# A change to a kernel

A Trainium2 kernel in raw Bass. Each change is traced through the code before it is run; then its result is given, and at the end why.

## The inputs

From the reference program:

~~~python
D_MODEL = 1024
BATCH = 1
SEQ = 256
DEPTH = 1
GRID_W = 64
CTX_LEN = 256
NORM_EPS = 1e-6
N_MOD = 6
NA_HEADS = 16
NA_HEAD_DIM = 64
NA_WIDTH = NA_HEADS * NA_HEAD_DIM
NA_KH = 8
NA_KW = 16
ROPE_BASE = 10000.0
SSD_WIDTH = 2 * D_MODEL
SSD_HEAD_DIM = 64
SSD_HEADS = SSD_WIDTH // SSD_HEAD_DIM
SSD_GROUPS = 4
SSD_STATE = 128
SSD_CONV = 5
SSD_CHUNK = 128
SSD_XBC = SSD_WIDTH + 2 * SSD_GROUPS * SSD_STATE
N_EXPERTS = 16
EXPERT_FF = 2048
EC_CAPACITY_FACTOR = 2
IN_COLS = 3 * NA_WIDTH + SSD_WIDTH + SSD_XBC + 2 * SSD_HEADS + 2 * D_MODEL
DEPTH_2 = 2
HEAD_DIM = 64
A_HEADS = 4
A_VDIM = 2 * HEAD_DIM
B_HEADS = 8
B_BRANCHES = ((128, 1), (512, 4), (2048, 16))
B_BLOCK = 128
C_HEADS = 16
C_Q_RANK = 384
C_KV_RANK = 256
C_NOPE = 64
C_ROPE = 32
C_VDIM = 64
C_SCALE = (C_NOPE + C_ROPE) ** -0.5
IDX_HEADS = 8
IDX_DIM = 64
IDX_ROPE = 32
TOPK_MAX = 256
Q_BLOCK = 128
D_FF = 4 * D_MODEL
PLE_DIM = 256
ROPE_THETA = 10000.0
EPS = 1e-6
N_EVEN = (DEPTH_2 + 1) // 2
F32 = jnp.float32
def setup_inputs(seed=0):
    out = dict(first_inputs(seed))
    for name, value in second_inputs(seed + 1).items():
        if name != "x":
            out[name + "_2"] = value
    return out
def setup_inputs(seed=0):
    import zlib
    import numpy as np
    out = dict(_drawn_inputs(seed))
    spreads = {}
    factors = {'norm_post_ffn': 3.268,
     'na_rpb': 7.136,
     'ssd_d_skip': 4.442,
     'g_cq_2': 2.743,
     'g_ckv_2': 5.435}
    for name, (base, spread) in spreads.items():
        noise = np.random.default_rng([zlib.crc32(name.encode()), seed]).standard_normal(out[name].shape)
        drawn = base * np.exp(spread * noise) if base else spread * noise
        out[name] = jnp.asarray(drawn.astype(out[name].dtype))
    for name, factor in factors.items():
        out[name] = (out[name] * factor).astype(out[name].dtype)
    return out
~~~

## The kernel

This version passes the check below. Parts that the changes do not touch are left out, as marked.

~~~python
from contextlib import ExitStack
import numpy as np
import concourse.bass as bass
from concourse import mybir
F32 = mybir.dt.float32
F32R = mybir.dt.float32r
ALU = mybir.AluOpType
ACT = mybir.ActivationFunctionType
AX = mybir.AxisListType
P = 128
L = 256
TT = L // P
D = 1024
KT = D // P
# ... lines 15 to 19 left out
WORK = 29120
# ... lines 21 to 24 left out
NE, FF, CAP = 16, 2048, 32
A_HEADS, B_HEADS = 4, 8
C_HEADS, CQ, CKV, CROPE, CNOPE = 16, 384, 256, 32, 64
IDX_HEADS, TOPK = 8, 64
# ... lines 29 to 94 left out
def blocks(w, kt, n):
    k, c = w.shape
    return w.reshape(k // (kt * P), kt, P, c // n, n).transpose(0, 3, 2, 1, 4).reshape(k // (kt * P), c // n, P, kt * n)
def layouts(v):
# ... lines 99 to 132 left out
    for n, c0, c1, kt, width in (("qk", 0, 2 * D, KT, 256), ("v", 2 * D, z0, 4, 512), ("z", z0, x0, KT, 256), ("x", x0, bc0, KT, 256),
                                 ("bc", bc0, dt0, KT, SSD_N), ("dt", dt0, dt0 + 2 * SSD_HEADS, KT, 2 * SSD_HEADS),
                                 ("g", dt0 + 2 * SSD_HEADS, w.shape[1], KT, 256)):
# ... lines 136 to 139 left out
    for n, kt in (("gate", 2), ("up", 2), ("down", 4)):
# ... lines 141 to 143 left out
    for n, kt, width in (("mlp_in", KT, 256), ("mlp_out", 4, 512), ("ple_proj", 2, D), ("ple_gate", KT, 512)):
# ... lines 145 to 148 left out
    out["w_oab"], out["w_oc"] = blocks(a["w_out_ab_2"][0], KT, 512), blocks(a["w_out_c_2"][0], KT, 512)
    c = a["w_in_c_2"][0]
    out["w_c0"], out["w_c1"] = blocks(c[:, 0:512], 4, 512), blocks(c[:, 512:], KT, c.shape[1] - 512)
    uq = a["w_uq_2"][0].reshape(CQ, C_HEADS // 2, 2, CNOPE + CROPE)
# ... lines 153 to 159 stand in the diff
    out["w_uk"] = blocks(a["w_uk_2"][0].reshape(CKV, -1), 2, D)
    out["w_uv"] = blocks(a["w_uv_2"][0].reshape(CKV, -1), 2, D)
    return {k: np.ascontiguousarray(x) for k, x in out.items()}
def build(nc, d, out):
    es = ExitStack()
    with es:
# ... lines 166 to 174 left out
        work = sb("work", [P, WORK])
        def parts_in_work(name, shape, at):
            return nc.alloc_sbuf_tensor_at(name, shape, F32R, offset=work_at + 4 * at)
# ... lines 178 to 193 left out
        gain = sb("gain", [P, 2, KT])
# ... lines 195 to 198 left out
        bank = [es.enter_context(nc.psum_tensor(f"bank{i}", [P, 512], F32)) for i in range(8)]
# ... lines 200 to 207 left out
        ident, ones = cm("ident"), cm("ones")
# ... lines 209 to 212 left out
            def take(self, *dims):
                n = int(np.prod(dims))
                v = work[:, self.at:self.at + n]
                self.at += n
                assert self.at <= self.end, self.at
                if len(dims) == 1:
                    return v
                names = "abcde"[:len(dims)]
                return v.rearrange(f"p ({' '.join(names)}) -> p {' '.join(names)}", **dict(zip(names, dims)))
# ... lines 222 to 228 left out
        gemm_ready, gemm_freed = sem("gemm_ready"), sem("gemm_freed")
# ... lines 230 to 261 left out
        GROUP, groups = {}, 0
# ... lines 263 to 271 left out
        SPLIT = []
        def chunk(name, src, kt, n, released=None, split=False):
            if released is None:
                used[0] += 1
                released = (chunk_used, used[0])
            CHUNK[name] = len(chunks)
            NAME_OF[len(chunks)] = name
            chunks.append((src, kt, n, released))
            if split:
                assert kt * n <= SLOT // 2
                SPLIT.append(name)
# ... lines 283 to 352 left out
        chunk("cin1", d["w_c1"][0, 0], KT, CW - 512, (gemm_ready, GROUP["cin"] + 4), True)
        chunk("cin0_1", d["w_c0"][1, 0], 4, 512, (gemm_ready, GROUP["cin"] + 3), True)
        for i in range(2):
# ... lines 356 to 363 stand in the diff
            _, kt, n, _ = chunks[c]
            return ring[:, c % SLOTS, 0:kt * n].rearrange("p (t n) -> p t n", t=kt)
        hi_made, lo_made = sem("hi_made"), sem("lo_made")
        def halves_of(name, memory):
            c = CHUNK[name]
            _, kt, n, _ = chunks[c]
            return [memory[:, c % SLOTS, i * SLOT // 2:i * SLOT // 2 + kt * n] for i in range(2)]
        def split_upper(act, name):
            c = CHUNK[name]
            act.wait_ge(slot_full[c % SLOTS], slot_count(c))
            act.copy(halves_of(name, ring_parts)[1], halves_of(name, ring)[0]).then_inc(hi_made, 1)
        def split_lower(dve, name):
            lo, hi = halves_of(name, ring_parts)
            dve.wait_ge(hi_made, SPLIT.index(name) + 1)
            dve.tensor_tensor(lo, halves_of(name, ring)[0], hi, ALU.subtract).then_inc(lo_made, 1)
        PIECE = 512
        def split_lower_pool(pool, name):
            lo, hi = halves_of(name, ring_parts)
            whole = halves_of(name, ring)[0]
            _, kt, n, _ = chunks[CHUNK[name]]
            pool.wait_ge(hi_made, SPLIT.index(name) + 1)
            for c in range(0, kt * n, PIECE):
                ins = pool.tensor_tensor(lo[:, c:c + PIECE], whole[:, c:c + PIECE], hi[:, c:c + PIECE], ALU.subtract)
            ins.then_inc(lo_made, 1)
# ... lines 388 to 391 left out
        def split_chunk(pe, name):
            _, kt, n, _ = chunks[CHUNK[name]]
            pe.wait_ge(lo_made, SPLIT.index(name) + 1)
            lo, hi = (x.rearrange("p (t n) -> p t n", t=kt) for x in halves_of(name, ring_parts))
            return hi, lo
# ... lines 397 to 405 left out
        def feat_groups(pe, name, blocks, rows, t0, t1, first, n_groups, ready=None):
# ... lines 407 to 432 left out
        def feat_groups_whole(pe, name, blocks, act, t0, t1, first, n_groups):
            w = slot(name)
            wait_chunk(pe, name)
            kt = chunks[CHUNK[name]][1]
            for i in range(n_groups):
                n = first + i
                if n >= 4:
                    pe.wait_ge(gemm_freed, n - 3)
                for k in range(kt):
                    last = pe.matmul(bank[n % 4][:, 0:t1 - t0], w[:, k, (blocks + i) * P:(blocks + i + 1) * P],
                                     act[:, k, t0:t1], start=k == 0, stop=k == kt - 1)
                last.then_inc(gemm_ready, 1)
        def token_groups_whole(pe, name, act, tiles, width, first):
            w = slot(name)
            wait_chunk(pe, name)
            kt = chunks[CHUNK[name]][1]
# ... lines 449 to 480 left out
        MERGE, EXPERTS, ATTENTION, MLP, PLE, LATENT = range(6)
# ... lines 482 to 485 left out
        AFTER_N = KT * L + TT * D
# ... lines 487 to 504 left out
        def norm_dve(dve, end, t):
# ... lines 506 to 508 left out
            dve.wait_ge(norm_std, 2 * NORMED.index(end) + t + 1)
# ... lines 510 to 525 left out
        def turn_tile(pe, end, t):
            for j in range(2):
                if end in NORMED:
                    pe.wait_ge(norm_done, 4 * NORMED.index(end) + 2 * t + j + 1)
# ... lines 530 to 536 left out
        def turned_tile(dve, end, t, mul=None, parts=False, lower=None):
# ... lines 538 to 574 left out
        def gained(dve, end, tmp, t, h):
            dve.wait_ge(post_squared, 4 * POSTED.index(end) + 2 * t + h + 1)
            dve.tensor_tensor(tmp[:, 2 * t + h, :], bank[4 + 2 * t + h][:, :], grow[:, 512 * h:512 * h + 512], ALU.mult).then_inc(post_gained, 1)
        def residual(dve, end, tmp, t):
            link = stepper(dve, dve_step)
            c = 36 + 8 * t
            dve.wait_ge(post_std, 2 * POSTED.index(end) + t + 1)
            link(dve.reciprocal(small[:, c:c + 1], small[:, c - 1:c]))
            dve.wait_ge(post_gained, 4 * POSTED.index(end) + 2 * t + 2)
# ... lines 584 to 590 stand in the diff
            if end in NORMED and not together:
                norm_dve(dve, end, 0)
            gained(dve, end, tmp, 1, 0)
            if not together:
                turned_tile(dve, end, 0, mul, parts)
            gained(dve, end, tmp, 1, 1)
            residual(dve, end, tmp, 1)
            if together:
                norm_dve(dve, end, 0)
                norm_dve(dve, end, 1)
# ... lines 601 to 606 stand in the diff
        r1.take(AFTER_H)
        hT_hi = parts_in_work("hT_hi", [P, KT, 2 * L], 0)
# ... lines 609 to 623 left out
        def first_root(act, i):
            act.wait_ge(sq_done, 2 * i + 2)
            act.activation(small[:, 8 + 2 * i:10 + 2 * i], small[:, 2 * i:2 * i + 2], ACT.Sqrt, bias=epsc[:, :], scale=1.0 / D).then_inc(std_done, 1)
# ... lines 627 to 638 left out
        def upper_rows(act, i, k):
            act.activation(hT_hi[:, k, i * L:(i + 1) * L], (xT, cT)[i][:, k, :], ACT.Identity,
                           bias=(mod, modc)[i][:, k:k + 1], scale=mul1[:, i, k:k + 1]).then_inc(upper_made, 1)
        def whole_rows(dve, i, k):
            dve.tensor_scalar((x_whole, c_whole)[i][:, k, :], (xT, cT)[i][:, k, :], mul1[:, i, k:k + 1],
                              (mod, modc)[i][:, k:k + 1], ALU.mult, ALU.add).then_inc(whole_made, 1)
# ... lines 645 to 649 left out
        def ada_act(act):
# ... lines 651 to 660 left out
            act.copy(hi[:, 0:1024], whole[:, 0:1024]).then_inc(first_halves, 1)
            act.copy(hi[:, 1024:2048], whole[:, 1024:2048]).then_inc(hi_made, 1)
# ... lines 663 to 671 left out
        def take_ctx(act, g):
            act.wait_ge(tr_ready, 4 + g + 1)
            act.copy(cT[:, 2 * g:2 * g + 2, :], bank[6 + g % 2][:, :].rearrange("p (k l) -> p k l", k=2)).then_inc(ctx_taken, 1)
# ... lines 675 to 840 left out
        AHEAD, TURN = 3, 4
        SCORES = (0, 1, 2, 7)
        SOFT = 4
# ... lines 844 to 846 left out
        class Attention:
# ... lines 848 to 859 left out
            together = 2
# ... lines 861 to 884 left out
        def att_dve(dve, A, after, lam_of=None, between={}):
# ... lines 886 to 944 left out
        def unit(u):
            return u // 4, u // 2 % 2, u % 2
        def head_of(u):
            blk, qt, side = unit(u)
            return 2 * blk + side
        def head_values(A, v, PT, heads, causal, first, store, banks=(4, 5)):
            def value(pe, u):
                blk, qt, side = unit(u)
# ... lines 953 to 965 left out
            def after(dve, u):
                blk, qt, side = unit(u)
# ... lines 968 to 1008 left out
        def first_queries(pe):
            x = [t[:, :, 0:L] for t in hT]
            def add(w, b, k, i, first=False, last=False):
                return pe.matmul(bank[b][:, 0:L], w[:, k, b % 2 * P:b % 2 * P + P], x[i][:, k, :], start=first, stop=last,
                                 skip_group_check=True)
            def parts(name):
# ... lines 1015 to 1251 left out
        def na_scores_of(hf):
            def scores(pe, u, b):
                blk, qt, side = unit(u)
# ... lines 1255 to 1937 left out
        pick_g = r5.take(NE, 4, CAP)
        xgT = r5.take(NE, KT, CAP)
        assert SPARE_AT[0] + SLOT == r5.at - NE // 2 * KT * CAP == SPARE_END
        PgT = r5.take(NE, L)
# ... lines 1942 to 1953 left out
        sg = work[:, KT * L - 2 * 512:KT * L].rearrange("p (i n) -> p i n", i=2)
        hid = r5.take(2, 512)
        hidT = r5.take(2, 512)
        yo = r5.take(2, 512)
        (logits_ready, aff_max, aff_exp, aff_done, aff_code_turned, place_pick_ready, gather_ready, gather_read,
         pgt_ready, pgt_done, pgate_done, pg_zeroed, xn_rounded, xn_split) = (sem(n) for n in (
# ... lines 1960 to 1969 left out
        def round_rows(act, t):
            act.wait_ge(norm_done, 4 * NORMED.index(MERGE) + 2 * t + 2)
            act.copy(xn_hi[:, t, :], xnm[:, t, :]).then_inc(xn_rounded, 1)
        def route_act(act):
# ... lines 1974 to 1976 left out
            route_exp(act, 1)
            grow_out(act.copy, act, 1)
# ... lines 1979 to 1985 stand in the diff
            turn_tile(pe, MERGE, 1)
            logits(pe, 1)
# ... lines 1988 to 2002 left out
        def gather(pe, half, first, last):
            experts = slice(HALF * half, HALF * half + HALF)
            for k in range(first, last):
# ... lines 2006 to 2008 left out
                for t in range(TT):
                    if k == 0:
                        pe.wait_ge(place_pick_ready, 2 * half + t + 2)
# ... lines 2012 to 2015 left out
        def gathered(dve, half):
            for k in range(KT):
                dve.wait_ge(gather_ready, KT * half + k + 1)
                dve.tensor_scalar(xgT[:, HALF * (1 - half):HALF * (2 - half), k, :],
                                  bank[2 + k % 2][:, 0:HALF * CAP].rearrange("p (e c) -> p e c", e=HALF),
                                  mul2[:, k:k + 1], mod[:, 24 + k:25 + k], ALU.mult, ALU.add).then_inc(gather_read, 1)
        def turn_gates(pe):
            for g in range(8):
                if g >= 2:
                    pe.wait_ge(pgt_done, g - 1)
# ... lines 2026 to 2032 stand in the diff
            grow_pool_in(pool, 1, gdiag4)
# ... lines 2034 to 2123 left out
        def expert_pe(pe, e, e2):
# ... lines 2125 to 2128 left out
            for which, ready in ((0, gate_ready), (1, up_ready)):
                if which == 0:
                    pe.wait_ge(gate_acted, e + 1)
                else:
                    pe.wait_ge(hid_done, e + 1)
                for c in range(4):
# ... lines 2135 to 2145 left out
                    if first and k < 2:
                        gather(pe, 0, 4 + 2 * k, 6 + 2 * k)
# ... lines 2148 to 2157 stand in the diff
            pe.wait_ge(hid_copied, e + 1)
            pe.wait_ge(yo_done, e + 1)
            for n in range(4):
# ... lines 2161 to 2163 left out
                for b in range(4):
                    for half in range(2):
                        q = 2 * half + b % 2
                        last = pe.matmul(bank[3][32 * q:32 * q + 32, :], hidT[:, e2, b * P + 32 * n:b * P + 32 * n + 32],
# ... lines 2168 to 2174 stand in the diff
                    pe.matmul(bank[4 + 2 * t + half][:, :], pg[:, e2, half, t * P:(t + 1) * P], yo[:, e2, :],
                              start=False, stop=False, skip_group_check=True).then_inc(scattered, 1)
        def experts_pe(pe):
            for e in range(2):
                expert_pe(pe, e, e)
            with pe.Fori(1, NE // 2) as i:
                for e2 in range(2):
                    expert_pe(pe, 2 * i + e2, e2)
# ... lines 2183 to 2192 stand in the diff
            act.sem_inc(gate_acted, 1)
            act.sem_inc(yo_done, 1)
# ... lines 2195 to 2201 left out
        def expert_dve(dve, e, e2, at):
            dve.wait_ge(scattered, 4 * e + 4)
            dve.tensor_scalar(xg[:, e2], xgT[:, bass.ds(e + at, 1)].rearrange("p e k c -> p (e k) c"), 1.0, None, ALU.mult).then_inc(xg_staged, 1)
# ... lines 2205 to 2208 left out
            dve.wait_ge(gate_acted, e + 2)
            dve.wait_ge(up_ready, e + 1)
            dve.tensor_tensor(hid[:, e2, :], bank[1][:, :], sg[:, e2, :], ALU.mult).then_inc(hid_done, 1)
        def experts_dve(dve):
            dve.sem_inc(hid_done, 1)
# ... lines 2214 to 2217 left out
            dve.wait_ge(pgt_done, 8)
# ... lines 2219 to 2225 left out
        def expert_dve_first(dve, e):
            dve.wait_ge(scattered, 4 * e + 4)
            if e == 0:
                dve.sem_inc(xg_staged, 1)
# ... lines 2230 to 2242 stand in the diff
        hid_hi = parts_in_work("hid_hi", [P, DFF // P, L], HID)
        hid_lo = parts_in_work("hid_lo", [P, DFF // P, L], HID + DFF // P * L)
# ... lines 2245 to 2247 left out
        tmpm = xnm.rearrange("p t (h n) -> p (t h) n", h=2)
# ... lines 2249 to 2271 left out
        def take_ple(act, l, i):
            t, h = i // 2, i % 2
            act.wait_ge(pp_ready, 4 * l + i + 1)
            act.copy(ppl[:, t, 512 * h:512 * h + 512], ple_bank(i)[:, :]).then_inc(pp_taken, 1)
        def mlp_pe(pe, l):
# ... lines 2277 to 2291 left out
            hid = hid_hi, hid_lo
# ... lines 2293 to 2316 left out
        def mlp_act(act, l):
            units = units_of(l)
            split_upper(act, units[SPLIT_EARLY])
            def round_hid(m):
                act.wait_ge(hid_squared, 2 * UPS * l + m + 1)
                act.copy(hid_hi[:, m, :], hid_s[:, m % HID_BUFS, :]).then_inc(hid_rounded, 1)
            for i in range(UPS):
                for m in (2 * i, 2 * i + 1):
# ... lines 2325 to 2328 left out
                    act.copy(hid_s[:, m % HID_BUFS, :], bank[n % 4][:, L:2 * L]).then_inc(hid_crossed, 1)
                    if m >= 1:
                        round_hid(m - 1)
                split_upper(act, units[i + SPLIT_EARLY + 1])
            round_hid(2 * UPS - 1)
# ... lines 2334 to 2339 stand in the diff
            split_lower(dve, units[SPLIT_EARLY])
            def lower_hid(m):
                dve.wait_ge(hid_rounded, 2 * UPS * l + m + 1)
                dve.tensor_tensor(hid_lo[:, m, :], hid_s[:, m % HID_BUFS, :], hid_hi[:, m, :], ALU.subtract).then_inc(hid_made, 1)
            for i in range(UPS):
                for m in (2 * i, 2 * i + 1):
# ... lines 2346 to 2348 left out
                    dve.tensor_tensor(s, s, bank[n % 4][:, 0:L], ALU.add).then_inc(gemm_freed, 1)
# ... lines 2350 to 2353 left out
                split_lower(dve, units[i + SPLIT_EARLY + 1])
            lower_hid(2 * UPS - 1)
# ... lines 2356 to 2362 stand in the diff
        def load_grow(pool, i):
            pool.wait_ge(x_done, 4 * (EXPERTS, ATTENTION, MLP, LATENT)[i] + 4)
# ... lines 2365 to 2381 left out
                        turn_tile(pe, PLE, 0)
        def ple_act(act, l):
# ... lines 2384 to 2393 stand in the diff
                    act.activation(gs[:, t, 512 * h:512 * h + 512], bank[(n + 2 * t + h) % 4][:, :], ACT.Sigmoid).then_inc(gemm_freed, 1)
# ... lines 2395 to 2403 stand in the diff
                    n = GROUP[f"ple{l}"] + 2 * t + h
                    dve.wait_ge(gemm_freed, n + 1)
# ... lines 2406 to 2408 left out
                    dve.tensor_tensor(x, x, gterm[:, h, :], ALU.add).then_inc(x_done, 1)
# ... lines 2410 to 2446 left out
        def ab_proj_act(act):
            split_upper(act, "ak_0")
            for t in "ab":
# ... lines 2450 to 2454 left out
                for i in range(TT):
                    n = GROUP[t + "v"] + i
                    act.wait_ge(gemm_ready, n + 1)
                    act.copy(v_ab[t][:, i, :], bank[n % 4][:, :]).then_inc(gemm_freed, 1)
# ... lines 2459 to 2462 left out
        def ab_proj_dve(dve):
            link = stepper(dve, dve_step)
            dve.wait_ge(lo_made, SPLIT.index("ak_0"))
# ... lines 2466 to 2479 left out
            for i in range(2):
                dve.tensor_tensor_reduce(out=oA[:, i, 0:HD], in0=hv[:, 2 * i, :], in1=hv[:, 2 * i + 1, :], scale=1.0, scalar=0.0,
                                         op0=ALU.mult, op1=ALU.add, accum_out=lam[:, i:i + 1]).then_inc(lam_sub_sum, 1)
# ... lines 2483 to 2485 left out
        def ab_att_pe(pe):
            def scores_a(pe, i, b):
                u, m = i // 2, i % 2
                h, qt = u // 2, u % 2
# ... lines 2490 to 2492 left out
            def value_a(pe, u):
                h, qt = u // 2, u % 2
# ... lines 2495 to 2514 left out
            def scores_b(pe, u, b):
                blk, qt, side = unit(u)
# ... lines 2517 to 2525 left out
        def ab_att_act(act):
# ... lines 2527 to 2531 left out
            act.activation(sub[:, 1, :], sub[:, 0, :], ACT.Sqrt, bias=epsc[:, :], scale=1.0 / P).then_inc(lam_sub_root, 1)
# ... lines 2533 to 2535 left out
        def ab_att_dve(dve):
# ... lines 2537 to 2544 left out
            dve.tensor_reduce(sub[:, 0, :], oA2, AX.X, ALU.add).then_inc(lam_sub_sum, 1)
# ... lines 2546 to 2556 left out
            close_dve(dve, ATTENTION, tmp_o, pc("mlp_pre2", 0, 8), parts=True)
        ro = Region(r6.at)
# ... lines 2559 to 2572 stand in the diff
        q_c = r9.take(C_HEADS, L)
        k_c = r9.take(C_HEADS, L)
        v_c = r9.take(TT, D)
# ... lines 2576 to 2579 left out
        s_c, pr_c, PT_c = r9.take(SOFT, L), r9.take(AHEAD, L), r9.take(3, TT, L)
        stc = r9.take(12)
        tmp_c = q_c.rearrange("p h l -> p (h l)")[:, 0:2 * D].rearrange("p (j n) -> p j n", j=4)
        q_rotated, sel_done = sem("q_rotated"), sem("sel_done")
# ... lines 2584 to 2597 stand in the diff
            rows = hn_hi, cin_lo
            def cin_part(n, t, name, first, kt, width):
                w = split_chunk(pe, name)
# ... lines 2601 to 2608 left out
            cin_part(n, 0, "cin1", 0, KT, CW - 512).then_inc(gemm_ready, 1)
# ... lines 2610 to 2612 left out
            cin_part(n + 1, 0, "cin0_1", 4, 4, 512).then_inc(gemm_ready, 1)
            pe.wait_ge(gemm_freed, n - 1)
            cin_part(n + 2, 1, "cin0_0", 0, 4, 512).then_inc(chunk_used, 1)
            cin_part(n + 2, 1, "cin0_1", 4, 4, 512).then_inc(gemm_ready, 1)
            pe.wait_ge(gemm_freed, n)
# ... lines 2618 to 2629 stand in the diff
                                    k == 0, k == kt - 1)
                last.then_inc(gemm_ready, 1)
# ... lines 2632 to 2638 stand in the diff
            pe.wait_ge(ct_out, 3)
            index_queries(0)
            pe.wait_ge(c_norm, 4)
            turn_block(3)
            turn_block(4)
            pe.wait_ge(c_rot, 2)
# ... lines 2645 to 2662 stand in the diff
                n = GROUP["uv"] + i
                pe.wait_ge(gemm_freed, n - 3)
                for k in range(2):
# ... lines 2666 to 2679 stand in the diff
            rows_product(pe, "o1", oTc, lambda pe: turn_tile(pe, LATENT, 0))
            ple_products(pe, 1, LATENT)
        def c_act(act):
            link = stepper(act, act_step)
            junk = acc.rearrange("p t l -> p (t l)")
            def latent_root(t, j):
                at, n = ((0, CQ), (CQ, CKV))[j]
                act.wait_ge(gemm_freed, GROUP["cin"] + (2, 2, 3, 4)[2 * t + j])
                link(act.activation(junk[:, 0:n], cct[:, t, at:at + n], ACT.Square, accum_out=stc[:, 2 * j + t:2 * j + t + 1]))
                act.activation(stc[:, 4 + 2 * j + t:5 + 2 * j + t], stc[:, 2 * j + t:2 * j + t + 1], ACT.Sqrt, bias=epsc[:, :],
                               scale=1.0 / n).then_inc(c_std, 1)
# ... lines 2691 to 2697 stand in the diff
                w = (512, CW - 512)[c]
                act.copy(cct[:, t, 512 * c:512 * c + w], bank[n % 4][:, 0:w]).then_inc(gemm_freed, 1)
                if i == 0:
                    split_upper(act, "qi_0")
# ... lines 2702 to 2735 stand in the diff
            att_act(act, AC, AC.hooks[2])
            split_upper(act, units_of(1)[0])
            close_attention_act(act, 1, LATENT, rows_ready, [ROWS["o1"] + j + 1 for j in range(4)], tmp_c)
        def c_pool(pool):
            pool.wait_ge(lo_made, SPLIT.index(C_LOWERED[0]))
# ... lines 2741 to 2743 left out
            for h in range(C_HEADS):
                pool.wait_ge(gemm_freed, GROUP["uq"] + h + 1)
                pool.tensor_tensor(q_c[:, h, :], q_c[:, h, :], tb(("cq_even", "cq_odd")[h % 2]), ALU.mult).then_inc(q_rotated, 1)
# ... lines 2747 to 2758 stand in the diff
                    for odd in range(2):
                        p = slice(64 - 64 * odd, 128 - 64 * odd)
                        ins = dve.tensor_copy(k_c[p, odd:C_HEADS:2, :], b[p, 0:L].unsqueeze(1).broadcast_to([64, C_HEADS // 2, L]))
# ... lines 2762 to 2765 left out
                ins.then_inc(ct_out, 1)
# ... lines 2767 to 2780 left out
            def normalise_latents(t, j):
                at, n = ((0, CQ), (CQ, CKV))[j]
# ... lines 2783 to 2797 left out
            rotate_keys(1)
            link(dve.tensor_scalar(wi, cct[:, :, CW - IDX_HEADS:CW], IDX_HEADS ** -0.5 * HD ** -0.5, None, ALU.mult))
# ... lines 2800 to 2807 stand in the diff
                dve.wait_ge(gemm_ready, g + 1)
                if h == 0:
                    dve.wait_ge(gemm_freed, g)
                dve.tensor_tensor(qi[:, h, :], bank[g % 4][:, 0:L], tb("ci"), ALU.mult).then_inc(gemm_freed, 1)
            for qt in range(TT):
                w = causal_w(qt)
                a, m = acc[:, qt, 0:w], mask_of(0, qt)
                for h in range(IDX_HEADS):
                    n = IDX_HEADS * qt + h
                    dve.wait_ge(ix_relu, n + 1)
                    dve.scalar_tensor_tensor(a, relu[:, n % 2, 0:w], wi[:, qt, h:h + 1], m if h == 0 else a, ALU.mult, ALU.add).then_inc(ix_added, 1)
                    dve.wait_ge(ix_added, n + 1)
            for qt in range(TT):
# ... lines 2821 to 2823 left out
                    link(dve.max(top9, a))
                    link(dve.match_replace(a, top9, a, -3e38))
# ... lines 2826 to 2831 stand in the diff
            close_dve(dve, LATENT, tmp_c, pc("mlp_pre2", 8, 8), parts=True)
        out_in = sem("out_in")
        block = es.enter_context(nc.Block())
        @block.sync
        def _(sp):
            sp.dma_start(cc, d["cc"]).then_inc(first_in, 16)
            sp.dma_start(ident, d["cst"][:, 0:P]).then_inc(first_in, 16)
            def load(c):
                src, kt, n, _ = chunks[c]
                if c >= SLOTS and chunks[c - SLOTS] is not None:
                    sp.wait_ge(*chunks[c - SLOTS][3])
                sp.dma_start(ring[:, c % SLOTS, 0:kt * n], src).then_inc(slot_full[c % SLOTS], 16)
# ... lines 2844 to 3012 left out
~~~

## The check

Each version is built for the chip and then run in the instruction-level simulator with its race detector on. The run must end, and the outputs must be finite and agree with the reference within bounds. A version can fail by a data race, a semaphore race, a deadlock, NaN or inf, wrong values, a read of memory that it has not written, or a refusal by the build. The simulator fills memory that was never written with NaN and refuses most reads of bytes that still belong to an earlier tile.

## Change 1, to the kernel above

~~~diff
--- before.py
+++ after.py
@@ -153,7 +153,7 @@
     plain, rotated = np.arange(CNOPE), np.arange(CROPE)
     even = np.concatenate([plain, CNOPE + rotated, CNOPE + (rotated ^ 16)])
     odd = np.concatenate([CNOPE + rotated, CNOPE + (rotated ^ 16), plain])
-    out["w_uq"] = blocks(np.stack([uq[:, :, 0][:, :, even], uq[:, :, 1][:, :, odd]], 2).reshape(CQ, -1), 3, D)
+    out["w_uq"] = blocks(np.stack([uq[:, :, 0][:, :, even], uq[:, :, 1][:, :, odd]], 2).reshape(CQ, -1), 3, 512)
     qi = a["w_qi_2"][0].reshape(CQ, IDX_HEADS, 64)
     out["w_qi"] = qi[:, :, np.concatenate([rotated, rotated ^ 16, 32 + rotated, 32 + rotated])].reshape(CQ, -1)
     out["w_qi"] = blocks(out["w_qi"], 3, 512)
@@ -356,8 +356,8 @@
             chunk(f"qi_{i}", d["w_qi"][0, i], 3, 512, (gemm_ready, GROUP["qi"] + 4 * i + 4), True)
         chunk("uk", d["w_uk"][0, 0], 2, D, (gemm_ready, GROUP["uk"] + C_HEADS // 2), True)
         chunk("uv", d["w_uv"][0, 0], 2, D, (gemm_ready, GROUP["uv"] + 4), True)
-        for i in range(2):
-            chunk(f"uq{i}", d["w_uq"][0, i], 3, D, (gemm_ready, GROUP["uq"] + 8 * i + 8))
+        for i in range(4):
+            chunk(f"uq_{i}", d["w_uq"][0, i], 3, 512, (gemm_ready, GROUP["uq"] + 4 * i + 4), True)
         second_layer_chunks(1, d["w_oc"])
         def slot(name):
             c = CHUNK[name]
@@ -584,7 +584,7 @@
             for h in range(2):
                 x = x_halves[t][h]
                 dve.scalar_tensor_tensor(x, tmp[:, 2 * t + h, :], small[:, c:c + 1], x, ALU.mult, ALU.add).then_inc(x_done, 1)
-        def close_dve(dve, end, tmp, mul=None, parts=False, together=False):
+        def close_dve(dve, end, tmp, mul=None, parts=False, together=False, before_last=None):
             for h in range(2):
                 gained(dve, end, tmp, 0, h)
             residual(dve, end, tmp, 0)
@@ -601,6 +601,8 @@
                 turned_tile(dve, end, 0, mul, parts)
             elif end in NORMED:
                 norm_dve(dve, end, 1)
+            if before_last is not None:
+                before_last(dve)
             turned_tile(dve, end, 1, mul, parts)
         r1 = Region()
         AFTER_H = KT * 2 * L
@@ -1979,7 +1981,7 @@
         def turned_gates_act(act):
             for g in range(8):
                 act.wait_ge(pgt_ready, g + 1)
-                act.copy(PgT.rearrange("p e l -> p (e l)")[:, 512 * g:512 * g + 512], bank[2 + g % 2][:, :]).then_inc(pgt_done, 1)
+                act.copy(PgT.rearrange("p e l -> p (e l)")[:, 512 * g:512 * g + 512], bank[g % 2][:, :]).then_inc(pgt_done, 1)
         def route_pe(pe):
             grow_pe(pe, 1, gdiag4)
             logits_start(pe, 1)
@@ -2026,7 +2028,7 @@
                 for i in range(4):
                     e, t = 2 * g + i // 2, i % 2
                     pe.wait_ge(pgate_done, 2 * e + t + 1)
-                    last = pe.transpose(bank[2 + g % 2][:, i * P:(i + 1) * P], pick_g[:, (2 * e + t) % NE], ident)
+                    last = pe.transpose(bank[g % 2][:, i * P:(i + 1) * P], pick_g[:, (2 * e + t) % NE], ident)
                 last.then_inc(pgt_ready, 1)
         def route_pool(pool):
             pool.wait_ge(grow_ready, 2)
@@ -2148,10 +2150,7 @@
                     if first and k == 7:
                         gather(pe, 1, 0, KT)
                         pe.wait_ge(gather_read, 2 * KT)
-                        turn_gates(pe)
             pe.wait_ge(hid_done, e + 2)
-            if first:
-                pe.wait_ge(pgt_done, 8)
             for b in range(4):
                 last = pe.transpose(bank[2][:, b * P:(b + 1) * P], hid[:, e2, b * P:(b + 1) * P], ident)
             last.then_inc(hid_turned, 1)
@@ -2168,7 +2167,11 @@
                                          w[:, b, 512 * half:512 * half + 512], start=n == 0 and b < 2,
                                          stop=n == 3 and b >= 2, tile_position=(0, 32 * q))
                 last.then_inc(expert_used if n < 3 else down_ready, 1)
+                if first and n == 1:
+                    turn_gates(pe)
             pe.wait_ge(yo_done, e + 2)
+            if first:
+                pe.wait_ge(pgt_done, 8)
             pe.wait_ge(pg_staged, 2 * e + 2)
             for t in range(TT):
                 for half in range(2):
@@ -2183,10 +2186,10 @@
         def expert_act(act, e, e2):
             act.wait_ge(gate_ready, e + 1)
             act.activation(sg[:, e2, :], bank[0][:, :], ACT.Silu).then_inc(gate_acted, 1)
+            act.wait_ge(hid_turned, e + 1)
+            act.copy(hidT[:, e2, :], bank[2][:, :]).then_inc(hid_copied, 1)
             if type(e) is int and e == 0:
                 turned_gates_act(act)
-            act.wait_ge(hid_turned, e + 1)
-            act.copy(hidT[:, e2, :], bank[2][:, :]).then_inc(hid_copied, 1)
             act.wait_ge(down_ready, e + 1)
             act.copy(yo[:, e2, :], bank[3][:, :]).then_inc(yo_done, 1)
         def experts_act(act):
@@ -2230,13 +2233,13 @@
                 gathered(dve, 1)
             else:
                 dve.tensor_scalar(xg[:, e], xgT[:, HALF + e], 1.0, None, ALU.mult).then_inc(xg_staged, 1)
+            dve.wait_ge(gate_acted, e + 2)
+            dve.wait_ge(up_ready, e + 1)
+            dve.tensor_tensor(hid[:, e, :], bank[1][:, :], sg[:, e, :], ALU.mult).then_inc(hid_done, 1)
             dve.wait_ge(pgt_done, 1)
             for half in range(2):
                 p0 = 64 * half
                 dve.tensor_scalar(pg[p0:p0 + 64, e, half, :], PgT[p0:p0 + 64, e, :], 1.0, None, ALU.mult).then_inc(pg_staged, 1)
-            dve.wait_ge(gate_acted, e + 2)
-            dve.wait_ge(up_ready, e + 1)
-            dve.tensor_tensor(hid[:, e, :], bank[1][:, :], sg[:, e, :], ALU.mult).then_inc(hid_done, 1)
         tab_in, pT_in = sem("tab_in"), sem("pT_in")
         hid_crossed, hid_squared, hid_rounded, hid_made = sem("hid_crossed"), sem("hid_squared"), sem("hid_rounded"), sem("hid_made")
         HID = AFTER_N + KT * L
@@ -2334,6 +2337,9 @@
             for u in units[UPS + SPLIT_EARLY + 1:]:
                 split_upper(act, u)
             close_act(act, MLP + 3 * l, rows_ready, [ROWS[f"dn{l}"] + j + 1 for j in range(4)], tmpm)
+        def before_gates(dve):
+            split_lower(dve, "cin0_0")
+            split_lower(dve, "cin1")
         def mlp_dve(dve, l):
             units = units_of(l)
             dve.wait_ge(lo_made, SPLIT.index(units[SPLIT_EARLY]))
@@ -2356,7 +2362,7 @@
             for u in units[UPS + SPLIT_EARLY + 1:]:
                 split_lower(dve, u)
             dve.wait_ge(grow_loaded, 16 * (2 * l + 2))
-            close_dve(dve, MLP + 3 * l, tmpm)
+            close_dve(dve, MLP + 3 * l, tmpm, before_last=before_gates if l == 0 else None)
         def split_early_pool(pool, l):
             for u in units_of(l)[:SPLIT_EARLY]:
                 split_lower_pool(pool, u)
@@ -2384,10 +2390,11 @@
             n = GROUP[f"ple{l}"]
             if l == 0:
                 split_upper(act, "cin0_0")
-                split_upper(act, "cin1")
             act.wait_ge(gemm_freed, n)
             for t in range(TT):
                 for h in range(2):
+                    if l == 0 and t == 0 and h == 1:
+                        split_upper(act, "cin1")
                     if l == 0 and t == 1 and h == 1:
                         split_upper(act, "cin0_1")
                     act.wait_ge(gemm_ready, n + 2 * t + h + 1)
@@ -2395,9 +2402,6 @@
                 if l == 0:
                     norm_act(act, PLE, t)
         def ple_dve(dve, l):
-            if l == 0:
-                split_lower(dve, "cin0_0")
-                split_lower(dve, "cin1")
             link = stepper(dve, dve_step)
             for t in range(TT):
                 for h in range(2):
@@ -2559,14 +2563,14 @@
         tmp_o = ro.take(4, 512)
         r9 = Region(AFTER_N)
         cct = r9.take(TT, CW)
-        cqT = r9.take(3, L)
-        latT_hi, latT_lo = (parts_in_work(n, [P, 5, L], r9.at + 5 * L * i) for i, n in enumerate(("latT_hi", "latT_lo")))
-        oTc = work[:, r9.at:r9.at + KT * L].rearrange("p (k l) -> p k l", k=KT)
-        r9.take(2, 5, L)
         krep = r9.take(TT, P)
         kirep = r9.take(TT, P)
         rot = r9.take(2, TT, 64)
         kiT = r9.take(L)
+        assert r9.at >= AFTER_N + KT * L
+        latT_hi, latT_lo = (parts_in_work(n, [P, 5, L], r9.at + 5 * L * i) for i, n in enumerate(("latT_hi", "latT_lo")))
+        oTc = work[:, r9.at:r9.at + KT * L].rearrange("p (k l) -> p k l", k=KT)
+        r9.take(2, 5, L)
         wi = r9.take(TT, IDX_HEADS)
         qi = r9.take(IDX_HEADS, L)
         cin_lo = parts_in_work("cin_lo", [P, KT, L], r9.at)
@@ -2584,14 +2588,16 @@
         (c_std, c_norm, c_rot, ct_ready, ct_out, ix_ready, ix_relu, ix_added) = (sem(n) for n in (
              "c_std", "c_norm", "c_rot", "ct_ready", "ct_out", "ix_ready", "ix_relu", "ix_added"))
         AC = Attention(2 * C_HEADS, 1, lambda u: causal_w(unit(u)[1]), lambda u: bsel[:, unit(u)[1], 0:causal_w(unit(u)[1])], C_SCALE, lambda i: s_c[:, i % SOFT, :], pr_c,
-                       lambda u: PT_c[:, head_of(u) % 3, 0:unit(u)[1] + 1, unit(u)[1] * P:unit(u)[1] * P + P], (3, 6))
+                       lambda u: PT_c[:, head_of(u) % 3, 0:unit(u)[1] + 1, unit(u)[1] * P:unit(u)[1] * P + P], (3, 6), (1, 2, 7, 0))
         AC.together = 1
         AC.values_first = counted["values"]
         AC.hooks = head_values(AC, v_c, PT_c, C_HEADS, True, counted["values"], lambda blk: oTc[:, blk, :])
         N_TURNED = 7
-        C_PRODUCTS, C_LOWERED = ("cin0_0", "cin1", "cin0_1", "qi_0", "qi_1"), ("uk", "uv")
+        C_LOWERED = "qi_1", "uk", "uv", "uq_0", "uq_1", "uq_2"
         lat_rounded, ROUNDED_ROWS = xn_rounded, TT
         latT = latT_hi, latT_lo
+        def latent_bank(i):
+            return bank[(6, 7, 4, 5, 6, 7, 6)[i]]
         def turned_latent_input(dve, t):
             turned_tile(dve, PLE, t, pc("mix_pre2", 8, 8), True, cin_lo)
         def c_pe(pe):
@@ -2618,12 +2624,12 @@
             cin_part(n + 3, 1, "cin1", 0, KT, CW - 512).then_inc(gemm_ready, 1)
             srcs = [cct[:, :, i * P:(i + 1) * P] for i in range(5)] + [kirep, krep]
             def turn_block(i):
-                if i >= 2:
-                    pe.wait_ge(ct_out, i - 1)
+                if i >= 4:
+                    pe.wait_ge(ct_out, 5 if i == 6 else i - 3)
                 for t in range(TT):
-                    last = pe.transpose(bank[6 + i % 2][:, t * P:(t + 1) * P], srcs[i][:, t, :], ident)
+                    last = pe.transpose(latent_bank(i)[:, t * P:(t + 1) * P], srcs[i][:, t, :], ident)
                 last.then_inc(ct_ready, 1)
-            def latent_group(name, n, w, c, first, kt):
+            def latent_group(n, w, c, first, kt):
                 pe.wait_ge(gemm_freed, n - 3)
                 for k in range(kt):
                     last = product3(pe, bank[n % 4][:, 0:L], [x[:, k, c:c + P] for x in w], [x[:, first + k, :] for x in latT],
@@ -2632,7 +2638,7 @@
             def index_queries(half):
                 w = split_chunk(pe, f"qi_{half}")
                 for i in range(4):
-                    latent_group("qi", GROUP["qi"] + 4 * half + i, w, i * P, 0, 3)
+                    latent_group(GROUP["qi"] + 4 * half + i, w, i * P, 0, 3)
             pe.wait_ge(c_norm, 3)
             for i in range(3):
                 turn_block(i)
@@ -2645,18 +2651,20 @@
             turn_block(5)
             turn_block(6)
             index_queries(1)
-            pe.wait_ge(gemm_freed, GROUP["uk"])
+            pe.wait_ge(ct_out, 5)
             w = split_chunk(pe, "uk")
             for n in range(2 * IDX_HEADS):
                 qt, h = n // IDX_HEADS, n % IDX_HEADS
+                if n % 2 == 0:
+                    latent_group(GROUP["uk"] + n // 2, w, n // 2 * P, 3, 2)
                 if n == 0:
                     pe.wait_ge(ct_out, 6)
+                if n < IDX_HEADS:
+                    pe.wait_ge(gemm_freed, GROUP["qi"] + h + 1)
                 if n >= 2:
                     pe.wait_ge(ix_relu, n - 1)
                 pe.matmul(bank[4 + n % 2][:, 0:causal_w(qt)], qi[:, h, qt * P:(qt + 1) * P], kiT[:, 0:causal_w(qt)],
                           start=True, stop=True).then_inc(ix_ready, 1)
-                if n % 2:
-                    latent_group("uk", GROUP["uk"] + n // 2, w, n // 2 * P, 3, 2)
             w = split_chunk(pe, "uv")
             for i in range(4):
                 h, t = i // 2, i % 2
@@ -2666,14 +2674,18 @@
                     last = product3(pe, bank[n % 4][:, :], [x[:, 3 + k, t * P:(t + 1) * P] for x in latT],
                                     [x[:, k, 512 * h:512 * h + 512] for x in w], k == 0, k == 1)
                 last.then_inc(gemm_ready, 1)
-            for i in range(2):
-                feat_groups_whole(pe, f"uq{i}", 0, cqT, 0, L, GROUP["uq"] + 8 * i, C_HEADS // 2)
-            pe.wait_ge(gemm_freed, GROUP["uq"] + C_HEADS)
-            pe.wait_ge(q_rotated, C_HEADS)
+            for h in range(C_HEADS):
+                if h % 4 == 0:
+                    w = split_chunk(pe, f"uq_{h // 4}")
+                latent_group(GROUP["uq"] + h, w, h % 4 * P, 0, 3)
             pe.wait_ge(sel_done, 1)
             pe.wait_ge(ct_out, N_TURNED)
             def scores(pe, u, b):
                 h, qt = head_of(u), unit(u)[1]
+                if qt == 0:
+                    pe.wait_ge(q_rotated, h + 1)
+                if u < 4:
+                    pe.wait_ge(gemm_freed, GROUP["uq"] + C_HEADS - (3, 2, 2, 0)[u])
                 return pe.matmul(b[:, 0:causal_w(qt)], q_c[:, h, qt * P:(qt + 1) * P], k_c[:, h, 0:causal_w(qt)], start=True, stop=True)
             att_pe(pe, AC, scores, AC.hooks[0])
             pe.wait_ge(att_stored, (AC.values_first + C_HEADS) // 2)
@@ -2691,7 +2703,7 @@
             def round_latent(i):
                 act.wait_ge(ct_ready, i + 1)
                 gain = pc("cq", i) if i < 3 else pc("ckv", i - 3)
-                act.activation(latT_hi[:, i, :], bank[6 + i % 2][:, 0:L], ACT.Copy, scale=gain).then_inc(lat_rounded, 1)
+                act.activation(latT_hi[:, i, :], latent_bank(i)[:, 0:L], ACT.Copy, scale=gain).then_inc(lat_rounded, 1)
             for i, (c, t) in enumerate(((1, 0), (0, 0), (0, 1), (1, 1))):
                 n = GROUP["cin"] + i
                 act.wait_ge(gemm_ready, n + 1)
@@ -2702,34 +2714,40 @@
                 if i == 1:
                     latent_root(0, 0)
                     latent_root(0, 1)
-                elif i >= 2:
-                    latent_root(1, i - 2)
+                elif i == 2:
+                    latent_root(1, 0)
             for i in range(3):
                 round_latent(i)
+            latent_root(1, 1)
             split_upper(act, "qi_1")
             for i in range(3, 5):
                 round_latent(i)
-            for name in C_LOWERED:
+            for name in ("uk", "uv", "uq_0"):
                 split_upper(act, name)
-            act.wait_ge(gemm_freed, GROUP["uk"])
             for n in range(2 * IDX_HEADS):
                 w = causal_w(n // IDX_HEADS)
                 act.wait_ge(ix_ready, n + 1)
                 if n >= 2:
                     act.wait_ge(ix_added, n - 1)
                 act.activation(relu[:, n % 2, 0:w], bank[4 + n % 2][:, 0:w], ACT.Relu).then_inc(ix_relu, 1)
+                if n == 1:
+                    act.wait_ge(gemm_freed, GROUP["uk"])
                 if n % 2:
                     b = n // 2
                     g = GROUP["uk"] + b
                     act.wait_ge(gemm_ready, g + 1)
                     link(act.copy(k_c[0:64, 2 * b, :], bank[g % 4][0:64, 0:L]))
                     act.copy(k_c[64:128, 2 * b + 1, :], bank[g % 4][64:128, 0:L]).then_inc(gemm_freed, 1)
+            split_upper(act, "uq_1")
             for i in range(4):
                 h, t = i // 2, i % 2
                 n = GROUP["uv"] + i
                 act.wait_ge(gemm_ready, n + 1)
                 act.copy(v_c[:, t, 512 * h:512 * h + 512], bank[n % 4][:, :]).then_inc(gemm_freed, 1)
+            split_upper(act, "uq_2")
             for h in range(C_HEADS):
+                if h == C_HEADS // 2:
+                    split_upper(act, "uq_3")
                 n = GROUP["uq"] + h
                 act.wait_ge(gemm_ready, n + 1)
                 act.copy(q_c[:, h, :], bank[n % 4][:, 0:L]).then_inc(gemm_freed, 1)
@@ -2747,12 +2765,10 @@
         def c_dve(dve):
             link = stepper(dve, dve_step)
             def turned_block(i):
-                b = bank[6 + i % 2]
+                b = latent_bank(i)
                 dve.wait_ge(ct_ready, i + 1)
                 if i < 5:
                     gain = pc("cq", i) if i < 3 else pc("ckv", i - 3)
-                    if i == 3:
-                        dve.tensor_tensor(cqT, latT_hi[:, 0:3, :], latT_lo[:, 0:3, :], ALU.add)
                     dve.wait_ge(lat_rounded, ROUNDED_ROWS + i + 1)
                     ins = dve.scalar_tensor_tensor(latT_lo[:, i, :], b[:, 0:L], gain, latT_hi[:, i, :], ALU.mult, ALU.subtract)
                 elif i == 6:
@@ -2800,8 +2816,6 @@
             dve.wait_ge(tab_in, 48)
             for h in range(IDX_HEADS):
                 g = GROUP["qi"] + h
-                if h == 0:
-                    split_lower(dve, "qi_1")
                 if h == 4:
                     for i in range(3, N_TURNED - 1):
                         turned_block(i)
@@ -2826,6 +2840,8 @@
                 link(dve.tensor_scalar(a, a, -2e38, NEG, ALU.is_gt, ALU.mult))
                 link(dve.tensor_tensor(bsel[:, qt, 0:w], a, m, ALU.add))
             dve.sem_inc(sel_done, 1)
+            dve.wait_ge(lo_made, SPLIT.index("uq_3"))
+            split_lower(dve, "uq_3")
             turned_block(N_TURNED - 1)
             att_dve(dve, AC, AC.hooks[1])
             dve.wait_ge(grow_loaded, 48)
~~~

### Trace

1. Hunks in order.
 - `w_uq` is blocked 512 wide, and chunks `uq_0..3` replace `uq0/uq1` and are split.
 - `close_dve` gains `before_last`.
 - The gate turning moves from banks 2/3 to 0/1, and from k == 7 into the down loop at n == 1. ACT and DVE orders in expert 0 follow it.
 - `before_gates` lowers cin0_0 and cin1 inside the MLP close. ACT raises cin1 after the first sigmoid.
 - r9 drops cqT and moves latT/oTc after kiT.
 - AC receives a tuple `(1, 2, 7, 0)`, and C_LOWERED grows.
 - `latent_bank` (6,7,4,5,6,7,6) is added with new `turn_block` waits.
 - uk groups precede the index scores. uq goes through `latent_group`. Score waits become per head.
 - ACT and DVE split calls are re-placed.

2. Shapes. The w_uq columns are 8·2·128 = 2048, so four blocks of [128, 3·512]. 3·512 = 1536 elements is below uk's 2·1024 = 2048, which already meets `assert kt * n <= SLOT // 2`. Pool pieces of 512 divide 1536. In `latent_group`, `h % 4 * P` reaches 384+128 = 512. `x[:, first + k]` with first 0, kt 3 takes the three cq blocks, the same rows that cqT summed. No printed use of cqT remains.

3. Does the gate turning overwrite bank 0 or 1 too early? Before it PE passes `pe.wait_ge(hid_done, e + 2)`. With the `sem_inc(hid_done, 1)` seed, that is the DVE product of expert 0, which read bank 1 and itself waited `gate_acted, e + 2`, so ACT has read bank 0. At g = 2, `pgt_done >= 1` frees bank 0; at g = 7, `pgt_done >= 6` frees bank 1. Expert 1's gate matmuls into bank 0 come after the new `pe.wait_ge(pgt_done, 8)`. The bank 3 sums stay open meanwhile, but the transposes clear bits only in banks 0 and 1, as the Trainium skill's PSUM page gives the zero region.

4. Can expert 0 lock up? PE turns hid, ACT copies hidT, PE runs n = 0 and 1, then turn_gates. ACT is by then in `turned_gates_act`. DVE finishes hid before waiting `pgt_done, 1`, so hid_done does not depend on the gates. PgT group 0 covers experts 0 and 1, both of which DVE reads after count 1. Bank 2, now guarded without pgt_done, was last read by `gathered`, closed by `pe.wait_ge(gather_read, 2 * KT)`. The pgate_done producer is not printed. Before this change PE waited on it after gather_read 16 and before hid, and none of DVE's printed work in between increments it, so a DVE producer would already have finished.

5. Does `before_gates` close a cycle? DVE sits before `turned_tile(dve, end, 1)` waiting for hi_made of cin1. ACT raises cin1 after the sigmoid of (0,0), which needs gemm_ready n+1. That gate product reads tile 0, turned by DVE earlier. A cycle would need PE to want turned tile 1 before finishing tile 0's gates; `ple_pe` is not printed, so this stays unproved. The chunk's load is no later than before, since ACT formerly raised it earlier. hi_made order stays cin0_0, cin1, cin0_1, and DVE lowers the first two after all MLP units.

6. Latent banks. Blocks 0 to 3 use 6,7,4,5 with no wait. Block 4 on bank 6 waits ct_out 1, block 5 on bank 7 waits 2, block 6 on bank 6 waits 5 (block 4 out). DVE bumps ct_out only after `lat_rounded`, so ACT's read of the same bank is covered too. Does ct_out 5 arrive? DVE makes 4 and 5 at h == 4, after qi groups 0 to 3, which `index_queries(0)` has produced; ACT rounds blocks 3 and 4 after raising qi_1. Block 4 of that call needs turn_block(4), and block 5 needs turn_block(5), which itself waits only for c_rot and ct_out 2. It closes.

7. Is latent_root(1, 1) too late on ACT? It now follows round_latent(2), which needs ct_ready 3, which needs c_norm 3 only. c_norm 4 is asked for later. The c_std order is unchanged: (0,0), (0,1), (1,0), (1,1). DVE's order among left-out lines cannot be read.

8. Index loop by hand. n = 0: uk group 0 waits gemm_freed uk−3 (a qi free), then ct_out 6 and qi head 0 freed; score into bank 4, whose block 2 is out (`ct_out, 5`). n = 1: bank 5, block 3 out. n = 2: group 1, then ix_relu 1. n = 8: group 4 waits uk+1, which ACT gives at its n = 1 after `act.wait_ge(gemm_freed, GROUP["uk"])`. That wait keeps ACT's increments behind all eight DVE increments, so the waits `qi + h + 1` can be met by DVE alone. ACT's relu at n = 2 wants ix_added 1, which DVE gives after all qi frees. n = 15 needs ix_relu 14, with no loop back.

9. Split order. ACT raises qi_1, uk, uv, uq_0, then uq_1 after the loop, uq_2 after uv, uq_3 at h = 8: the chunk order. Pool lowers qi_1 through uq_2, starting after `lo_made >= SPLIT.index("qi_1")`, and its list loop is unprinted. DVE takes uq_3 after `wait_ge(lo_made, SPLIT.index("uq_3"))`, so counts remain ordered. PE at h = 12 waits for DVE, which has only selection ahead of it, needing ix_relu alone. ACT reaches h = 8 because PE's uq_2 weights are from Pool. Pool's rotation loop follows its lowering and asks nothing of uq_3 before h = 12.

10. Score waits. u = 0..3 wait for uq frees 13, 14, 14, 16. On banks 1, 2, 7, 0 these fit last groups 12, 13, –, 15 exactly if GROUP["uq"] mod 4 is 1. Otherwise bank 1's last group could still be being read by ACT. From cin to uq there are 4+8+8+4 = 24 groups, so the residue equals cin's; its base is left out. Bank 7's block 5 is covered by `ct_out, N_TURNED`. `q_rotated, h + 1` covers heads 0 and 1 at qt = 0, and qt = 1 reuses those heads. Whether the class takes a tenth argument is also unprinted.

11. Memory. CW is 384+256+32+64+8 = 744, on the reading that the printed widths are its columns. cct 1488 + krep 256 + kirep 256 + rot 256 + kiT 256 = 2512, above KT·L = 2048, so the assert holds. oTc lies over latT (2048 of 2560). The uq matmuls now read latT, but oTc is stored only after value matmuls, later in PE's order, and the TensorE page states that matmuls complete in program order. cin_lo slides down 768; what the PLE scratch occupies is left out.

12. Weighing. No printed line yields a fault. The riskiest new access is the first score into bank 1 after fewer frees; `pe.wait_ge(gemm_freed, GROUP["uq"] + C_HEADS - (3, 2, 2, 0)[u])` closes it under a residue of 1, for which the tuple and the bank order look jointly chosen. Next are the hidden PE order in step 5 and the shifted cin_lo. The forecast is that the version passes, with a race the likeliest alternative.

Verdict before the run: it passes the check (chance of passing: 75 in 100).

### Result

The version passed the check.

## Why change 1 passed

A near version failed with a semaphore race:

~~~text
SemaphoreRace: Activation (I-10762) increments semaphore 112:gemm_freed from 165 to 166 and is not ordered after PE (I-7366)'s wait for it >= 163, which can be met by DVE (I-13854) (incremented it to 163) and also by this update: on hardware the wait may pass after either.
~~~

From that version to this one (the hunks that bear on the fault; 9 others are left out):

~~~diff
--- before.py
+++ after.py
@@ -2729,4 +2731,6 @@
                     act.wait_ge(ix_added, n - 1)
                 act.activation(relu[:, n % 2, 0:w], bank[4 + n % 2][:, 0:w], ACT.Relu).then_inc(ix_relu, 1)
+                if n == 1:
+                    act.wait_ge(gemm_freed, GROUP["uk"])
                 if n % 2:
                     b = n // 2
~~~

Two engines increment `gemm_freed`: DVE for the eight qi groups, ACT for the uk groups. PE now starts uk groups, and waits `gemm_freed, GROUP["qi"] + h + 1`, while qi frees may be outstanding. A bare count does not say who raised it, so ACT's first uk free must not come before DVE's last qi free. In this version ACT passes `if n == 1:` / `act.wait_ge(gemm_freed, GROUP["uk"])` before its first `k_c` copies increment. All eight DVE frees are then in, and every PE wait up to that count is met by DVE alone.

The near version had no such wait. Its message shows an ACT increment from 165 to 166 unordered with PE's wait for 163, which DVE had met. If `GROUP["uk"]` is 165, that PE wait is likely uk group 1's `pe.wait_ge(gemm_freed, n - 3)`, 166 − 3. Group 0 needs only 162, so an ACT free could then make 163 in place of DVE's sixth. The rule, one wait met by different increments, comes from the message. The wait cannot lock: DVE's qi frees need no relu, and PE has issued all qi groups before the loop. The nine other hunks of the near diff are left out as not bearing on the fault, so what they change cannot be read here.

On a chip. No chip run of this version is shown, and a pass in the simulator leaves that open.

The trace in hindsight. Step 8 decided it: "That wait keeps ACT's increments behind all eight DVE increments" is the protection whose absence failed the near version. One reason in step 9 names the wrong chunk: ACT reaches h = 8 once the groups of heads 0 to 7 are ready, and those use uq_0 and uq_1, not uq_2; Pool lowers these two as well, so the conclusion stands. Recounted: 2512 words before latT, 24 groups from cin to uq, the frees 13, 14, 14, 16, and uk+1 for group 4 all hold. Step 12 ranked the bank 1 score above this wait; that was a ranking, not a wrong fact. Its residue of 1 was a guess from left-out lines; a `GROUP["uk"]` of 165, likely from the message, gives uq 177, residue 1. Steps 4, 5, 7, 9, 10 and 11 also left doubts on unprinted lines (the pgate_done producer, `ple_pe`, DVE's order, Pool's list, the tenth argument, cin_lo); the pass settles them for the simulator only.

To carry over. When a change lets one engine wait on a shared counting semaphore earlier, check each count against every engine that increments it: an increment that a wait does not count must be ordered after that wait or after the increments it counted, for example by the later incrementer's own wait for the earlier one's final count.
